# A change to a kernel

A Trainium2 kernel in raw Bass. Each change is traced through the code before it is run; then its result is given, and at the end why.

## The inputs

From the reference program:

~~~python
D_MODEL = 1024
BATCH = 1
SEQ = 1024
DEPTH = 2
GRID_W = 64
CTX_LEN = 256
N_MIXERS = 2
MIXER_MLA = 0
MIXER_CONV = 1
N_HEADS = 8
QK_NOPE = 128
QK_ROPE = 64
V_HEAD = 128
Q_LORA = 256
KV_LORA = 128
CONV_W = 3
D_FF = ((8 * D_MODEL + 3 * 256 - 1) // (3 * 256)) * 256
ROPE_THETA = 10000.0
NORM_EPS = 1e-6
Q_BLOCK = 128
ATTN_SCALE = 1.0 / math.sqrt(QK_NOPE + QK_ROPE)
N_MLA_LAYERS = (DEPTH + N_MIXERS - 1) // N_MIXERS
N_CONV_LAYERS = DEPTH // N_MIXERS
kernel_name = "hybrid_mla_shortconv_dit_block"
_drawn_inputs = setup_inputs
def setup_inputs(seed: int = 0) -> dict:
    key = jax.random.key(seed)
    ks = jax.random.split(key, 24)
    f32 = jnp.float32
    def nrm(k, shape, scale):
        return jax.random.normal(k, shape, f32) * scale
    def gain(k, shape):
        return 1.0 + 0.02 * jax.random.normal(k, shape, f32)
    d = D_MODEL
    return {
        "x": nrm(ks[0], (BATCH, SEQ, d), 1.0),
        "c": nrm(ks[1], (BATCH, d), 1.0),
        "ctx": nrm(ks[2], (BATCH, CTX_LEN, d), 1.0),
        "c_ctx": nrm(ks[3], (d,), 1.0),
        "ada_w": nrm(ks[4], (DEPTH, d, 6 * d), 0.5 * d ** -0.5),
        "ada_b": nrm(ks[5], (DEPTH, 6 * d), 0.02),
        "norm_mix": gain(ks[6], (DEPTH, d)),
        "norm_ffn": gain(ks[7], (DEPTH, d)),
        "mla_w_dq": nrm(ks[8], (N_MLA_LAYERS, d, Q_LORA), d ** -0.5),
        "mla_q_norm": gain(ks[9], (N_MLA_LAYERS, Q_LORA)),
        "mla_w_uq": nrm(ks[10], (N_MLA_LAYERS, Q_LORA, N_HEADS * (QK_NOPE + QK_ROPE)), Q_LORA ** -0.5),
        "mla_w_dkv": nrm(ks[11], (N_MLA_LAYERS, d, KV_LORA + QK_ROPE), d ** -0.5),
        "mla_kv_norm": gain(ks[12], (N_MLA_LAYERS, KV_LORA)),
        "mla_w_ukv": nrm(ks[13], (N_MLA_LAYERS, KV_LORA, N_HEADS * (QK_NOPE + V_HEAD)), KV_LORA ** -0.5),
        "mla_w_o": nrm(ks[14], (N_MLA_LAYERS, N_HEADS * V_HEAD, d), (N_HEADS * V_HEAD) ** -0.5),
        "conv_w_in": nrm(ks[15], (N_CONV_LAYERS, d, 3 * d), d ** -0.5),
        "conv_w": nrm(ks[16], (N_CONV_LAYERS, CONV_W, d), CONV_W ** -0.5),
        "conv_w_out": nrm(ks[17], (N_CONV_LAYERS, d, d), d ** -0.5),
        "ffn_w_gate": nrm(ks[18], (DEPTH, d, D_FF), d ** -0.5),
        "ffn_w_up": nrm(ks[19], (DEPTH, d, D_FF), d ** -0.5),
        "ffn_w_down": nrm(ks[20], (DEPTH, D_FF, d), D_FF ** -0.5),
        "final_norm": gain(ks[21], (d,)),
    }
def setup_inputs(seed=0):
    import zlib
    import numpy as np
    out = dict(_drawn_inputs(seed))
    spreads = {}
    factors = {'ctx': 6.91,
     'norm_mix': 4.946,
     'norm_ffn': 6.331,
     'mla_q_norm': 8.0,
     'mla_kv_norm': 8.0,
     'final_norm': 2.752}
    for name, (base, spread) in spreads.items():
        noise = np.random.default_rng([zlib.crc32(name.encode()), seed]).standard_normal(out[name].shape)
        drawn = base * np.exp(spread * noise) if base else spread * noise
        out[name] = __import__('jax').numpy.asarray(drawn.astype(out[name].dtype))
    for name, factor in factors.items():
        out[name] = (out[name] * factor).astype(out[name].dtype)
    return out
~~~

## The kernel

This version passes the check below. Parts that the changes do not touch are left out, as marked.

~~~python
from collections import defaultdict
from contextlib import ExitStack
import numpy as np
import concourse.bass as bass
from concourse import mybir
F32 = mybir.dt.float32
F32R = mybir.dt.float32r
ALU = mybir.AluOpType
ACT = mybir.ActivationFunctionType
AX_X = mybir.AxisListType.X
P = 128
D = 1024
T = 1024
TC = 256
TK = T + TC
KD = D // P
HT = 512
HEADS = 8
NOPE, ROPE, VH = 128, 64, 128
QL, KVL = 256, 128
QK = QL // P
FF = 2816
FFN_BLOCKS = FF // (2 * P)
CONV_BLOCKS = D // (2 * P)
EPS = 1e-6
SCALE = float(1.0 / np.sqrt(NOPE + ROPE))
KT = TK // P
HW = 2 * P + P + 2 * P
SHIFT1, SCALE1, GATE1, SHIFT2, SCALE2, GATE2 = range(6)
N_PE_MOD = 2 * KD
N_ATT_MOD = 4 * KD
PRO_TILES = 4
W_KV, W_KR, W_Q0, W_Q1 = range(PRO_TILES)
MASK16 = [(p + 16) % 32 for p in range(32)]
COND = 32
SEL_BANK = (4, 5)
def mod_col(layer, group):
    return (layer * 6 + group) * KD
class Counts:
    def __init__(self):
        self.n, self.i, self.per, self.start = defaultdict(int), None, {}, {}
    def add(self, name, k=1):
        self.n[name] += k
    def at(self, name, back=0):
        v = self.n[name] - back
        per = self.per.get(name, 0) if self.i is not None else 0
        return self.i * per + v if per else v
    def enter(self, i, per):
        self.i, self.per, self.start = i, per, dict(self.n)
    def leave(self, passes):
        for name, v in list(self.n.items()):
            rise = v - self.start.get(name, 0)
            assert rise == self.per.get(name, 0), (name, rise)
            self.n[name] = self.start.get(name, 0) + rise * passes
# ... lines 55 to 61 stand in the diff
PARTS_AT = {6: (0,), 7: (1,), 8: (2,), 9: (3,), 0: (4,), 1: (5, 6), 2: (7,), 3: (8,), 4: (9, 10), 5: (11,)}
EXP_AT = {9: 0, 2: 1, 4: 2, 6: 3}
EARLY_PARTS = 4
def group_script(gb, last):
    out = []
    def scores(k):
        group = gb + 2 if k >= 6 else gb + 1
        if last and group > 3:
            return
        for n in PARTS_AT[k]:
            out.append(("S", group, n))
            if n % 3 == 2:
                out.append(("M", group, n // 3))
# ... lines 75 to 83 stand in the diff
                out.append(("X", group, EXP_AT[k]))
        scores(k)
        if k == 0:
# ... lines 87 to 103 stand in the diff
            if k in (0, 4):
                out.append(("F", gb, k // 4))
    return out
def head_parity(gb):
    return 0 if gb % 4 in (1, 2) else 1
def pair_leads(gb):
    return head_parity(gb) == 0
PRE_ITEMS = [("HW", -3, 0), ("UV", -3, 0), ("W", -3, 0), ("R", -3, 0), ("Q", -3, 0)]
FIRST_ITEMS = ([item for n in range(9) for item in
                [("S", 0, n)] + ([("M", 0, n // 3)] if n % 3 == 2 else [])
                + ([("X", 0, n // 3 - 1)] if n % 3 == 0 and n else [])]
               + [("R", -3, 1), ("S", 0, 9), ("S", 0, 10), ("X", 0, 2), ("HW", -1, 0), ("Q", -3, 1), ("S", 0, 11),
                  ("W", -1, 0), ("F", -3, 1), ("M", 0, 3), ("X", 0, 3), ("Q", -1, 0),
                  ("Q", -1, 1)]
               + [("S", 1, 0), ("S", 1, 1), ("S", 1, 2), ("M", 1, 0), ("T", 0, 0), ("X", 1, 0), ("S", 1, 3),
                  ("T", 0, 1)])
QUERY_B_SUM, QUERY_B_ROWS = ("S", 0, 2), ("S", 0, 3)
QUERY_B_DIAG, QUERY_B_LAST = ("M", 0, 0), ("M", 0, 1)
TOK_ORDER = (2, 0, 1)
def ring_items(items):
    return [item for item in items if item[0] in RING_KINDS]
def value_parity(gb):
    return 1 if gb in (0, 3) else 0
J_XA, J_CTX, J_XB, J_QA, J_KVC, J_KVA, J_KVB, J_QB, J_MIX = range(9)
def job_cols(j):
    return TC if j in (J_CTX, J_KVC) else HT
def job_n(j):
    return {J_KVC: KVL, J_KVA: KVL, J_KVB: KVL, J_QA: QL, J_QB: QL}.get(j, D)
def job_banks(j):
    if j in (J_KVB, J_QB):
        return 7, 7
    if j < J_MIX:
        return 6, 7
    if j == J_MIX + 7:
        return 2, 3
    return (0, 1) if j % 2 == 0 else (6, 7)
AFTER = [(mod_col(0, SHIFT2), 2), (mod_col(1, SHIFT1), 3), (mod_col(1, SHIFT2), 4)]
GATES = [mod_col(0, GATE1), mod_col(0, GATE2), mod_col(1, GATE1), mod_col(1, GATE2)]
A, B = 0, 1
def wo_at(n):
    return PRO_TILES + (0, 1, 2, 3, 4, 5, 8, 9)[n]
def f0_at(n):
    return PRO_TILES + (n + 6 if n < 2 else n + 8)
CONV_AT = PRO_TILES + 8 + 6 * FFN_BLOCKS
F1_AT = CONV_AT + 6 + 8 * CONV_BLOCKS - 6
def conv_in_at(n):
    return CONV_AT + n if n < 6 else CONV_AT + 6 + 8 * (n // 6 - 1) + 2 + n % 6
def f1_at(n):
    return F1_AT + n
def pair_tiles(at, blk, f):
    return [("gate", f, at(6 * blk + 2 * f), 2 * f), ("up", f, at(6 * blk + 2 * f + 1), 2 * f + 1)]
def conv_tiles(blk, order):
    slot = {("c", 0): 0, ("x", 0): 1, ("b", 0): 6, ("c", 1): 2, ("x", 1): 3, ("b", 1): 7}
    return [(name, f, conv_in_at(6 * blk + 3 * f + "cxb".index(name)), slot[name, f]) for name, f in order]
def tile_stream():
    out = [(("out", 0, "wo", n), wo_at(n), n) for n in range(HEADS)]
    def block(phase, blk, tiles):
        out.extend(((phase, blk, name, f), at, slot) for name, f, at, slot in tiles)
    block("f0", 0, pair_tiles(f0_at, 0, 0) + pair_tiles(f0_at, 0, 1))
    block("f0", 0, [("down", f, f0_at(4 + f), 4 + f) for f in range(2)])
    for blk in range(CONV_BLOCKS):
        block("conv", blk, [("out", f, CONV_AT + 6 + 8 * blk + f, 4 + f) for f in range(2)])
        if blk < CONV_BLOCKS - 1:
            block("conv", blk + 1,
                  conv_tiles(blk + 1, (("c", 0), ("x", 0), ("c", 1), ("x", 1), ("b", 0), ("b", 1))))
    block("f1", 0, pair_tiles(f1_at, 0, 0) + pair_tiles(f1_at, 0, 1))
    block("f1", 0, [("down", f, f1_at(4 + f), 4 + f) for f in range(2)])
    return out
GATE, UP = 0, 1
WINO = FFN_BLOCKS - 1
KH = KD // 2
PRODUCTS = ((GATE, "A11"), (GATE, "A12"), (UP, "A11"), (UP, "A12"), (GATE, "S2"), (GATE, "S3"), (UP, "S2"),
            (UP, "S3"), (GATE, "S1"), (UP, "S1"), (GATE, "A22"), (UP, "A22"), (GATE, "S4"), (UP, "S4"))
PRODUCTS_END = ((GATE, "A11"), (GATE, "A12"), (UP, "A11"), (UP, "A12"), (GATE, "S2"), (GATE, "S3"), (UP, "S2"),
                (UP, "S3"), (GATE, "A22"), (UP, "A22"), (GATE, "S1"), (UP, "S1"), (GATE, "S4"), (UP, "S4"))
WINO_B = {"A11": "B11", "A12": "B21", "S4": "B22", "A22": "T4", "S1": "T1", "S2": "T2", "S3": "T3"}
SUMS = ("S3", "S1", "S2", "S4")
N_PROD = len(PRODUCTS)
READS = (("C11", GATE), ("C11", UP), ("U2", GATE), ("U3", GATE), ("U2", UP), ("U3", UP), ("U5", GATE), ("C22", GATE),
         ("U5", UP), ("C22", UP), ("C21", GATE), ("C21", UP), ("C12", GATE), ("C12", UP))
# ... lines 184 to 240 left out
QUARTER = (slice(HT, HT + QT), slice(HT + QT, T))
# ... lines 242 to 254 left out
def build(nc, x_t, ctx_t, cc, c_row, ada_pe, ada_rows, vec, consts, rope, head_w, stream, out_t):
# ... lines 256 to 296 left out
    qn_hi, qn_lo = pair("qn", [QK, T], K0 + 20480)
    tab = sb("tab", [2, T], F32, K0 + 36864)
# ... lines 299 to 326 left out
    tok_hi, tok_lo = pair("tok", [KT, P], A0 + 40960)
    olat_hi, olat_lo = pair("olat", [HT], A0 + 51200)
    qa = [pair(f"qa{p}", [T], A0 + 55296 + 12288 * p) for p in range(2)]
    qr = [sb(f"qr{p}", [T], F32R, A0 + 55296 + 12288 * p + 8192) for p in range(2)]
# ... lines 331 to 343 left out
    x = sb("x", [KD, T], F32, K0)
    h = sb("h_hi", [KD, T], F32R, B0), sb("h_lo", [KD, T], F32R, H0 + 2048)
# ... lines 346 to 348 left out
    g_hi, g_lo = pair("g", [2, T], G0)
# ... lines 350 to 357 left out
    zb = [sb(f"zb{f}", [T + 2], F32, X0 + 4096 + 4128 * f) for f in range(2)]
# ... lines 359 to 361 left out
    g_full = [sb("g_full0", [2, T], F32, G0), sb("g_full1", [2, T], F32, G0 + 8192)]
# ... lines 363 to 368 left out
    halves = (slice(0, HT), slice(HT, T))
# ... lines 370 to 428 left out
    HALF = (slice(0, HT), slice(HT, T))
# ... lines 430 to 482 left out
    def _(sp):
# ... lines 484 to 591 left out
        def wino_in(s):
            rows = list(ROWS_OF.get(s, ()))
# ... lines 594 to 610 left out
            for n in ROWS_OF.get(s + 1, ())[:1]:
# ... lines 612 to 642 left out
    def _(pe):
# ... lines 644 to 769 left out
        def ring(kind):
# ... lines 771 to 775 left out
            kinds.append(kind)
# ... lines 777 to 806 left out
        def query_item(kind, k):
            bank = ring(kind)
            if kind == "W":
# ... lines 810 to 814 left out
                turned["W"] = C.n["rd"]
            elif kind == "R":
# ... lines 817 to 819 left out
            else:
                pe.wait_ge(rd, C.at("rd", C.n["rd"] - turned["W"]))
# ... lines 822 to 848 left out
        def item(kind, gb, k, last_pass=False):
            if kind == "S":
                return scores_part(gb, k)
            if kind == "T":
                if k == 0:
                    pe.wait_ge(ex, C.at("ex", C.n["ex"] - tiles_done[gb]))
                bank = ring("T")
# ... lines 856 to 860 left out
            elif kind == "PV":
                if last_pass and gb == 3 and k >= 1 and k <= KD:
# ... lines 863 to 867 left out
                mm3(ps[:, 7, :], (tok_hi, tok_lo), (ALL, k, ALL), (pt_hi, pt_lo),
                    (ALL, (10 * gb + k) % 4, ALL), k == 0, k == KT - 1).then_inc(pv, 1)
# ... lines 870 to 881 left out
            elif kind in ("W", "R", "Q"):
                query_item(kind, k)
        def group(gb, last_pass):
            for kind, group_n, k in group_script(gb, last_pass):
                item(kind, group_n, k, last_pass)
        def enter_groups():
# ... lines 888 to 890 left out
            turned["W"] = 0
        turned["W"] = 0
        pe.wait_ge(bias_set, 1)
        item("W", -3, 0)
# ... lines 895 to 899 left out
        item("R", -3, 0)
        job_sum(J_KVB)
        item("Q", -3, 0)
# ... lines 903 to 909 left out
        for b in TOK_ORDER:
            for t in range(min(4, KT - 4 * b)):
# ... lines 912 to 916 left out
        for entry in FIRST_ITEMS:
            if entry == ("R", -3, 1):
# ... lines 919 to 938 left out
        for gb in range(4):
# ... lines 940 to 970 left out
        def inner(phase, half, turn, order, job_at=()):
# ... lines 972 to 1185 left out
    def _(act):
# ... lines 1187 to 1249 left out
        def ring_out(kind, k, gb, par, group_n):
# ... lines 1251 to 1254 left out
            if kind == "W":
                copy(wa_hi[:].rearrange("p k n -> p (k n)"), ps[:, bank, 0:QK * P]).then_inc(ra, 1)
            elif kind == "Q":
                copy(qa[par][0][:, HALF[k]], ps[:, bank, :]).then_inc(ra, 1)
            elif kind == "R":
# ... lines 1260 to 1264 left out
            elif kind == "T":
# ... lines 1266 to 1278 left out
        def prepare(what, n, half=None):
# ... lines 1280 to 1283 left out
        def head_hi(gb):
            C.add("in_head", 64 if pair_leads(gb) else 16)
            act.wait_ge(in_head, C.at("in_head"))
            used = slice(0, HW if pair_leads(gb) else 3 * P)
# ... lines 1288 to 1297 left out
        def item(kind, gb, k, group_n=0):
# ... lines 1299 to 1306 left out
        def group(gb, last_pass, group_n):
            for kind, turn, k in group_script(gb, last_pass):
                item(kind, turn, k, group_n)
                if kind == "PV":
                    if last_pass and (gb, k) in PREP:
# ... lines 1312 to 1343 left out
        kv_squares(J_KVC, T, 1, 1)
# ... lines 1345 to 1347 left out
        item("W", -3, 0)
# ... lines 1349 to 1355 left out
        item("R", -3, 0)
        job_sqrt(J_KVB)
        item("Q", -3, 0)
# ... lines 1359 to 1363 left out
        for at, b in enumerate(TOK_ORDER):
            n = min(4, KT - 4 * b)
# ... lines 1366 to 1383 left out
        for gb in range(4):
# ... lines 1385 to 1664 left out
    def _(dve):
# ... lines 1666 to 1766 left out
        def ring_lo(kind, k, gb, par):
# ... lines 1768 to 1773 left out
            if kind == "R":
                dve.sem_inc(wait_end, 1)
            if kind == "W":
                lo_part(wa_lo[:].rearrange("p k n -> p (k n)"), ps[:, bank, 0:QK * P],
                        wa_hi[:].rearrange("p k n -> p (k n)")).then_inc(rd, 1)
            elif kind == "R":
                nc.vector.stream_shuffle(qsh[k][:], qsb[k][:], MASK16).then_inc(q_sh, 1)
            elif kind == "T":
# ... lines 1782 to 1787 left out
                C.add("q_rot")
                dve.wait_ge(q_rot, C.at("q_rot"))
            rows = (slice(0, ROPE), slice(ROPE, P))
            full, top, low = qsb[k][rows[par], :], qr[par][rows[par], HALF[k]], qr[par][rows[1 - par], HALF[k]]
            own(nc.vector.tensor_copy(top, full))
            last = lo_part(low, full, top)
            if k == 0 and first:
                last.then_inc(q_first, 1)
            elif k == 0:
                own(last)
            else:
                last.then_inc(q_ready, 1)
        def to_x(d, m, gate):
            half = d % 2
            dve.wait_ge(dn, 8 * d + m + 1)
            if d < 2:
                dve.wait_ge(in_x[m], 16)
            nc.vector.scalar_tensor_tensor(out=x[:, m, HALF[half]], in0=ps[:, out_bank(d, m), :],
                                           scalar=mods[:, gate + m:gate + m + 1], in1=x[:, m, HALF[half]],
                                           op0=ALU.mult, op1=ALU.add).then_inc(xe, 1)
        def low(phase, blk, name, f):
            key = (phase, blk, name, f)
            dst = wo_lo if phase == "out" and f < HEADS // 2 else w_lo
            tile_lo(dst[:, TILE_SLOT[key], :], w_hi[:, TILE_SLOT[key], :], TILE_N[key] % 2)
        def split_head(n, half):
            C.add("o_h")
            dve.wait_ge(o_h, C.at("o_h"))
            at = 1 + 2 * n + half
            lo_part(o_lo[:, at, :], o[:, at, :], o_hi[n // 4, half][:, n % 4, :]).then_inc(gl, 1)
        def prepare(what, n, half=None):
            if what == "wo":
                low("out", 0, "wo", n)
            else:
                split_head(n, half)
        def mods_ready():
            first = slice(N_PE_MOD, N_PE_MOD + N_ATT_MOD - 8)
            dve.wait_ge(mod_out, HEADS // 2 - 1)
            own(nc.vector.tensor_tensor(mods[:, first], mods[:, first], adab[:, first], ALU.add))
            scale_vec(2, mods[:, mod_col(0, SCALE2):mod_col(0, SCALE2) + KD], 1).then_inc(sv_set, 1)
        def head_lo(gb):
            C.add("hw_h")
            dve.wait_ge(hw_h, C.at("hw_h"))
            used = slice(0, HW if pair_leads(gb) else 3 * P)
            lo_part(hw_lo[:, used], hraw[:, used], hw_hi[:, used]).then_inc(hw_l, 1)
        def value_lo(par):
            C.add("uv_h")
            dve.wait_ge(uv_h, C.at("uv_h"))
            lo_part(uv[par][1][:], hraw[:, HW:HW + P], uv[par][0][:]).then_inc(uv_l, 1)
        def row_max(j):
            C.add("s_mm")
            dve.wait_ge(s_mm, C.at("s_mm"))
            own(nc.vector.tensor_reduce(mx_raw[:, j % 2:j % 2 + 1], flat[:, TK * (j % 2):TK * (j % 2 + 1)], AX_X,
                                        ALU.max))
            nc.vector.tensor_scalar(nmax[:, j % 2:j % 2 + 1], mx_raw[:, j % 2:j % 2 + 1], -SCALE, None, ALU.mult)\
                .then_inc(mx, 1)
        def row_inverse(gb):
            C.add("ex", 4)
            dve.wait_ge(ex, C.at("ex"))
            first = 4 * (gb % 2)
            own(nc.vector.reciprocal(rinv[:, first:first + 4], rsum[:, first:first + 4]))
            own(nc.vector.tensor_copy(rinv_hi[:], rinv[:, first:first + 4]))
            nc.vector.tensor_tensor(inv_hi[:], ident[:].unsqueeze(1).broadcast_to([P, 4, P]),
                                    rinv_hi[:].bitcast(F32).unsqueeze(2).broadcast_to([P, 4, P]), ALU.mult)
            own(lo_part(rinv_lo[:], rinv[:, first:first + 4], rinv_hi[:]))
            nc.vector.tensor_tensor(inv_lo[:], ident[:].unsqueeze(1).broadcast_to([P, 4, P]),
                                    rinv_lo[:].unsqueeze(2).broadcast_to([P, 4, P]), ALU.mult).then_inc(ri, 1)
        def value_latent():
            C.add("pv", KT)
            dve.wait_ge(pv, C.at("pv"))
            dve.wait_ge(ra, C.at("ra"))
            C.add("ol_r")
            nc.vector.tensor_tensor(olat[:], ps[:, 7, :], inv_rows[:], ALU.mult).then_inc(ol_r, 1)
        def value_split():
            dve.wait_ge(ol_r, C.at("ol_r"))
            own(nc.vector.tensor_copy(olat_hi[:], olat[:]))
            lo_part(olat_lo[:], olat[:], olat_hi[:]).then_inc(ol_l, 1)
        def item(kind, gb, k):
            if kind == "M":
                row_max(k)
            elif kind == "V":
                row_inverse(gb)
            elif kind == "PV" and k == KT - 1:
                value_latent()
            elif kind in RING_KINDS:
                ring_lo(kind, k, gb, head_parity(gb))
                if kind == "T" and k == 1 and gb > 0:
                    value_split()
            elif kind == "HW":
                head_lo(gb)
            elif kind == "UV":
                value_lo(head_parity(gb))
            elif kind == "F":
                rope_done(k, head_parity(gb), gb == -3)
        def mod_row(gb, k):
            n = 2 * gb + k
            C.add(f"in_mod{k}", 16)
            dve.wait_ge(in_mod[k], C.at(f"in_mod{k}"))
            if n == 0 and (C.i is not None or C.n["mod_out"]):
                dve.wait_ge(mod_out, C.at("mod_out"))
            nc.vector.scalar_tensor_tensor(out=mod_raw[:, k, :], in0=mod_raw[:, k, :], scalar=1.0, in1=row_a[:],
                                           op0=ALU.mult, op1=ALU.mult, accum_out=mod_new[:, n:n + 1])\
                .then_inc(mod_p, 1)
        def group(gb, last_pass):
            for kind, turn, k in group_script(gb, last_pass):
                if kind == "PV":
                    if last_pass and gb >= 2:
                        if gb == 3 and k in MOD_LAST:
                            mod_row(*MOD_LAST[k])
                    elif k in MOD_AT:
                        mod_row(gb, MOD_AT[k])
                    if last_pass and (gb, k) in PREP_LOW:
                        prepare(*PREP_LOW[gb, k])
                    if last_pass and gb == 3 and 2 <= k:
                        to_x(D_OUT, k - 2, GATES[0])
                    if last_pass and (gb, k) == (3, 1):
                        mods_ready()
                item(kind, turn, k)
                if last_pass and (kind, gb, k) == ("PV", 3, KT - 1):
                    value_split()
        lows("a", 0, KD)
        job_diag(J_XA)
        ada_row_out(0, 3)
        both = ada_picked(0)
        own(nc.vector.tensor_tensor(mods[:, KD:2 * KD], both[:, 0, :], adab[:, KD:2 * KD], ALU.add))
        scale_vec(1, mods[:, KD:2 * KD], 0).then_inc(sv_set, 1)
        own(nc.vector.tensor_tensor(ctx_mod[:, KD:2 * KD], both[:, 1, :], adab[:, KD:2 * KD], ALU.add))
        scale_vec(0, ctx_mod[:, KD:2 * KD], 0).then_inc(sv_ctx, 1)
        dve.wait_ge(sv_set, 1)
        scaled_lows("lat", W_Q0, PRO_TILES)
        scaled_lows("lat", W_KV, W_Q0)
        lows("ctx", 0, KD)
        by_rstd(tmp[0][:], 0, J_XA, 1).then_inc(q_t, 1)
        dve.wait_ge(sv_ctx, 1)
        scaled_lows("ctx", W_KV, W_Q0)
        by_rstd(tmp[1][:], 1, J_XA, 2).then_inc(q_t, 1)
        ada_row_out(1, 5)
        job_diag(J_CTX)
        lows("b", 0, 4)
        both = ada_picked(1)
        own(nc.vector.tensor_tensor(cond[:, :, 0], both[:, 0, :], adab[:, 0:KD], ALU.add))
        nc.vector.tensor_tensor(cond[:, :, 1], both[:, 1, :], adab[:, 0:KD], ALU.add).then_inc(shift_set, 1)
        lows("b", 4, KD)
        dve.wait_ge(pj, 4)
        by_rstd(kvf[:, T:TK], 2, J_CTX, 3).then_inc(kv_t, 1)
        by_rstd(rsb[0][:, 0:TC], 3, J_CTX, 4).then_inc(kr_t, 1)
        item("HW", -3, 0)
        item("UV", -3, 0)
        own(nc.vector.memset(olat_hi[:].bitcast(F32), 0.0))
        nc.vector.memset(olat_lo[:].bitcast(F32), 0.0).then_inc(ol_l, 1)
        for t in uv[1]:
            own(nc.vector.memset(t[:].bitcast(F32), 0.0))
        by_rstd(kvf[:, 0:HT], 0, J_XA, 5).then_inc(kv_t, 1)
        dve.wait_ge(bias_sel, 1)
        nc.vector.tensor_copy(bias_sb[:].rearrange("p n j -> p (n j)"),
                              ps[:, SEL_BANK[1], 0:2 * PRO_TILES]).then_inc(bias_set, 1)
        dve.wait_ge(bias_set, 1)
        job_diag(J_XB)
        keys_in(0, 3, J_CTX, 4, 1)
        keys_out(0, T, TC)
        job_diag(J_QA)
        keys_in(1, 1, J_XA, 6, 0)
        item("W", -3, 0)
        job_diag(J_KVC)
        queries(J_QA, 0)
        by_rstd(kvf[:, HT:T], 2, J_XB, 7).then_inc(kv_t, 1)
        job_diag(J_KVA)
        latents(J_KVC, T, 1)
        keys_out(1, 0, HT)
        keys_in(2, 3, J_XB, 8, 0)
        job_diag(J_KVB)
        latents(J_KVA, 0, 0)
        item("R", -3, 0)
        dve.wait_ge(in_tab, 16)
        own(nc.vector.tensor_tensor(rsb[0][:], rsb[0][:], tab[:, 0, HALF[B]], ALU.mult))
        own(nc.vector.tensor_tensor(rsh[0][:], rsh[0][:], tab[:, 1, HALF[B]], ALU.mult))
        own(nc.vector.tensor_tensor(rsb[0][:], rsb[0][:], rsh[0][:], ALU.add))
        item("Q", -3, 0)
        latents(J_KVB, HT, 0)
        keys_out(2, HT, HT)
        nc.vector.memset(mx_raw[:], 0.0).then_inc(ol_r, 1)
        C.n["ol_r"] = 1
        C.n["pv"] = 4
        item("F", -3, 0)
        by_rstd(tmp[0][:], 3, J_XB, 9).then_inc(q_t, 1)
        by_rstd(tmp[1][:], 4, J_XB, 10).then_inc(q_t, 1)
        for at, b in enumerate(TOK_ORDER):
            n = min(4, KT - 4 * b)
            dve.wait_ge(tok_h, at + 1)
            lo_part(tok_lo[:, 4 * b:4 * b + n, :].rearrange("p k n -> p (k n)"), ps[:, 5 + b, 0:n * P],
                    tok_hi[:, 4 * b:4 * b + n, :].rearrange("p k n -> p (k n)")).then_inc(tok_done, 1)
        own(nc.vector.tensor_copy(ones_r[:], ones[:]))
        for entry in FIRST_ITEMS:
            item(*entry)
            if entry == QUERY_B_DIAG:
                job_diag(J_QB)
                queries_scaled()
            if entry == QUERY_B_LAST:
                queries_split()
        dve.wait_ge(silu_done, 2)
        passes = HEADS // 2 - 1
        with dve.Fori(0, passes) as i:
            C.enter(i, {"ra": RING_PASS, "s_mm": 16, "ex": 16, "hw_h": 2, "uv_h": 2, "q_rot": 2, "pv": 40, "ol_r": 4,
# ... lines 1990 to 1994 left out
        for gb in range(4):
# ... lines 1996 to 2088 left out
        def part(s, what, mat):
            dve.wait_ge(prod, product_n(s, mat, READ_OF[what]) + 1)
            at = product_bank(s, mat, READ_OF[what])
            f, cols = CORNER_F.get(what), HALF[CORNER_HALF.get(what, 0)]
# ... lines 2093 to 2120 left out
        def row_f_at(s, n):
            for row in ROWS_OF.get(s, ())[n:n + 1]:
# ... lines 2123 to 2450 left out
    def _(pool):
# ... lines 2452 to 2472 left out
        def group(gb, last_pass):
            for kind, _, k in group_script(gb, last_pass):
                if kind == "R":
                    rotate_queries(k)
        rotate_queries(0)
        for kind, _, k in FIRST_ITEMS:
            if kind == "R":
# ... lines 2480 to 2486 left out
        for gb in range(4):
# ... lines 2488 to 2511 left out
def kernel(x, c, ctx, c_ctx, ada_w, ada_b, norm_mix, norm_ffn, mla_w_dq, mla_q_norm, mla_w_uq, mla_w_dkv,
# ... lines 2513 to 2521 left out
    def per_feature(a):
        return np.asarray(a).reshape(-1, P).T
# ... lines 2524 to 2555 left out
    token = np.arange(T)
# ... lines 2557 to 2562 left out
    arrays = {
        "x_t": np.asarray(x)[0].T, "ctx_t": np.asarray(ctx)[0].T, "cc": cc, "c_row": np.asarray(c)[0],
        "ada_pe": cols(ada_w[0][:, :2 * D]), "ada_rows": np.concatenate([rows(ada_w[0][:, 2 * D:].T), rows(ada_w[1].T)]),
# ... lines 2566 to 2570 left out
    out_t = nc.dram_tensor("out_t", (D, T), F32, kind="ExternalOutput").ap()
    build(nc, *aps, out_t)
    result = run_bass_kernel_spmd(nc, [arrays], core_ids=[0]).results[0]["out_t"]
    return np.ascontiguousarray(result.T)[None]
~~~

## The check

Each version is built for the chip and then run in the instruction-level simulator with its race detector on. The run must end, and the outputs must be finite and agree with the reference within bounds. A version can fail by a data race, a semaphore race, a deadlock, NaN or inf, wrong values, a read of memory that it has not written, or a refusal by the build. The simulator fills memory that was never written with NaN and refuses most reads of bytes that still belong to an earlier tile.

## Change 1, to the kernel above

~~~diff
--- before.py
+++ after.py
@@ -55,7 +55,8 @@
         self.i = None
 RING_KINDS = ("T", "OH", "B", "W", "R", "Q")
 SPLIT_KINDS = {"T", "W", "Q"}
-QUERY_STAGE = (("W", 0), ("R", 0), ("R", 1), ("Q", 0), ("Q", 1))
+LEAD_AT = {3: (("W", 0), ("R", 0)), 5: (("R", 1),), 7: (("Q", 0),), 9: (("Q", 1),)}
+FOLLOW_AT = {3: (("W", 0),), 7: (("Q", 0),), 9: (("Q", 1),)}
 NORM_AT = {4: 0, 8: 1, 12: 2}
 MOD_AT = {5: 0, 7: 1}
 MOD_LAST = {1: (2, 0), 3: (2, 1), 5: (3, 0), 7: (3, 1)}
@@ -75,9 +76,10 @@
     for k in range(KT):
         if k > 0:
             out.append(("PV", gb, k))
-        group, at = (gb, k + 2) if k + 2 < KT else (gb + 1, k + 2 - KT)
-        if not (last and group > 3):
-            out.append(("T", group, at))
+        for n in (k + 2, k + 3) if k % 2 == 0 else ():
+            group, at = (gb, n) if n < KT else (gb + 1, n - KT)
+            if not (last and group > 3):
+                out.append(("T", group, at))
         if k in EXP_AT:
             group = gb + 2 if k == 9 else gb + 1
             if not (last and group > 3):
@@ -87,17 +89,15 @@
             out.append(("PV", gb, 0))
         if k == 1:
             out.append(("OH", gb, 0))
-        if k == 4:
+        if k == 5:
             out.append(("B", gb, 0))
         if k == 2:
             out.append(("V", gb, 0))
         if gb % 2 == 1 and not last:
             if k == 1:
                 out.append(("HW", gb, 0))
-            if 4 <= k <= 8:
-                kind, half = QUERY_STAGE[k - 4]
-                if kind != "R" or pair_leads(gb):
-                    out.append((kind, gb, half))
+            for kind, half in (LEAD_AT if pair_leads(gb) else FOLLOW_AT).get(k, ()):
+                out.append((kind, gb, half))
         if gb % 2 == 0 and not (last and gb == 2):
             if k == 3:
                 out.append(("UV", gb, 0))
~~~

### Trace

1. Hunks, in order.
 - Hunk 1 replaces `QUERY_STAGE` by `LEAD_AT` and `FOLLOW_AT`. It touches ring items W, R, Q (`wa_hi`/`wa_lo`, `qsb`, `qsh`, `qa`) and semaphores `ra`, `rd`, `q_sh`, `q_rot`.
 - Hunk 2 emits T items in pairs at even k instead of one per k. It touches `pt_hi`/`pt_lo` slots, the ring banks, and every action keyed to a T item.
 - Hunk 3 moves B from k = 4 to k = 5 (`inv_rows`, ring) and takes the query items from the new tables.
 PE, ACT, DVE and Pool regenerate their order from the one `group_script`.

2. Query counts. Old lead order (gb = 1) was W, R0, R1, Q0, Q1 at k = 4..8; new is W, R0 at 3, R1 at 5, Q0 at 7, Q1 at 9. The follower (gb = 3) was W, Q0, Q1 and still is, at 3, 7, 9. Per-pass totals are unchanged, so the totals entered by `C.enter` (`RING_PASS`, `q_rot` 2) stay met. No use of `QUERY_STAGE` appears in the printed code outside the replaced lines; some lines are left out.

3. Does Q1 at k = 9 still precede its users? `F` comes in the following even group at k = 0 and k = 4, after k = 9. Scores in group 2 switch at k = 6 to group `gb + 2` = 4, which needs `qa[0]`; Q1 in group 1 comes before. Are old readers of `qa[0]` gone? Group 1's parts end at k = 5 of gb = 0, before gb = 1, k = 7. Both directions hold in script order.

4. Does R0 at k = 3 overwrite `qsb` too early? The follower's `rope_done` reads `qsb[k]` at k = 0 and k = 4 of gb = 0. R0 comes at k = 3 of gb = 1, several ring items later on the DVE. `rope_done(1)` at gb = 0, k = 4 is followed on the DVE by T6, T7 and later split items, whose `rd` counts release banks to the PE before R0 can be produced. The exact ACT waits of the R branch are left out; the visible order gives no fault.

5. W to Q: `turned["W"] = C.n["rd"]`, then `pe.wait_ge(rd, C.at("rd", C.n["rd"] - turned["W"]))`. The back count is taken from the running count, so the extra T items between W and Q shift both terms alike. This closes.

6. T order with KT = 10.
 - k = 0: T2, T3. k = 2: T4, T5. k = 4: T6, T7. k = 6: T8, T9. k = 8: T(gb+1, 0), T(gb+1, 1).
 - Old: k = 8 gave T(gb+1, 0) and k = 9 gave T(gb+1, 1).
 The per-group count is ten either way. In the last pass with gb = 3, group 4 is skipped in both versions.

7. `pt` slots, from `(10 * gb + k) % 4`. For gb = 0, T0..T3 fill 0..3 before PV0. T4 and T5 at k = 2 need slots 0 and 1, read by PV0 and PV1; both precede. At k = 8, T(1,0) and T(1,1) take slots 2 and 3, read by PV6 and PV7; both precede. T(1,2) and T(1,3) at the next k = 0 take slots 0 and 1, read by PV8 and PV9; both precede. No cycle follows from the slots. The slot-free wait of the ACT T branch is left out, so its value is unchecked.

8. Probabilities. T(gb+1, 0) waits for its group's exponentials; X(gb+1, 3) is at k = 6, before k = 8. X(gb+2, 0) at k = 9 follows T(gb, 9), now at k = 6. This is safer than before.

9. B at k = 5. `row_inverse` (V, k = 2) precedes it. `value_latent` at PV k = 9 waits `ra` at the DVE's running count, which includes a B at k = 5. `inv_rows` is ready in time.

10. Actions keyed to T. The DVE `item` holds `if kind == "T" and k == 1 and gb > 0:` with `value_split()`, where `gb` is the item's own group (`item(kind, turn, k)`). Also `elif kind == "PV" and k == KT - 1:` with `value_latent()`. Where does T(gb+1, 1) stand against PV(gb, 9)?
 - Old: at k = 9 the script appends PV(gb, 9) first and then T(gb+1, 1). So `value_latent` writes `olat`, raises `ol_r`, and the split follows.
 - New: T(gb+1, 1) is appended at k = 8, one iteration ahead of PV(gb, 9). So `value_split` runs before `value_latent`.

11. Does a wait hold the early split back? `value_split` has `dve.wait_ge(ol_r, C.at("ol_r"))`. The increment `C.add("ol_r")` is in `value_latent`, not yet traced at that point.
 - First trip, gb = 0: the prologue's `nc.vector.memset(mx_raw[:], 0.0).then_inc(ol_r, 1)` and `C.n["ol_r"] = 1` give a target of 1, already met. The split copies `olat` before any `value_latent`.
 - Next, gb = 1: the target is 2, raised by group 0's `value_latent`. The split at T(2,1) takes group 0's latent; group 1's comes after it.
 - Middle passes: one group late every time, across the pass boundary too.
 The wait therefore passes and blocks nothing.

12. Who consumes the split? `OH` at k = 1 of the next group is the output-head item, paired with `ol_l`. The prologue zeroes `olat_hi` and `olat_lo` and raises `ol_l` once, which serves the first dummy OH. OH in gb = 1 should use group 0's latent but gets whatever the split at gb = 0, k = 8 found. OH in gb = 2 gets group 0's latent instead of group 1's. In the last pass the added `value_split` after PV(3, 9) splits group 3 correctly, but group 2's latent is overwritten in `olat` without ever being split. Head outputs land under the wrong group.

13. Does this become a hang or a race instead? The `ol_l` increments stay one per split, so PE waits are met. The early rewrite of `olat_hi` at k = 8 against OH at k = 1 is separated by later ring items, whose PE results the DVE consumes in between. `value_latent` rewrites `olat` after the split on the same DVE queue; its wait on `pv` is for later PE work, so a race between the two is not settled here. No cycle appears.

14. What does the first early split read? `olat` is a full-precision buffer whose allocation is left out. No printed line writes it before `value_latent`; the memsets cover only `olat_hi` and `olat_lo`. If its bytes were never written, NaN or an unwritten read is met first. This kernel lays many buffers over the same addresses (`x` at K0, `tab` at K0 + 36864, several at A0 offsets), so leftover prologue bytes are quite possible, which would be finite. The address cannot be settled from the printed lines.

15. Weighing. The certain fault on every schedule is the split running one group ahead of its latent. The waits are satisfied, so it is silent, and attention outputs are attached to the wrong query halves and heads. Wrong values is the main forecast; a NaN or unwritten read at the very first split is the alternative if `olat` lies on untouched bytes.

Verdict before the run: it gives wrong values (chance of passing: 4 in 100).

### Result

The version read memory that it had not written, or went out of bounds.

~~~text
RuntimeError: Attempt to read data for sbuf tensor olat_139 (id: 96) accessed memory that's potentially conflicting with
  - bias_row_115 (line 260, 
~~~

## Trying a fix

Steps 10, 11 and 14 found it: the early `value_split` passes its `ol_r` wait and reads `olat` before any `value_latent`. The message names that read of `olat_139` (id 96), over bytes of `bias_row_115` (line 260); it is cut there. The split must follow its own group's latent.

~~~diff
--- before.py
+++ after.py
@@ -1871,6 +1871,4 @@
             elif kind in RING_KINDS:
                 ring_lo(kind, k, gb, head_parity(gb))
-                if kind == "T" and k == 1 and gb > 0:
-                    value_split()
             elif kind == "HW":
                 head_lo(gb)
@@ -1903,5 +1901,5 @@
                         mods_ready()
                 item(kind, turn, k)
-                if last_pass and (kind, gb, k) == ("PV", 3, KT - 1):
+                if kind == "PV" and k == KT - 1:
                     value_split()
         lows("a", 0, KD)
~~~

Each group now splits its latent right after `value_latent` in every pass, so the first read of `olat` follows its write and `OH` gets the previous group's latent. Four splits per pass keep the `ol_l` total, and the `pv` wait orders the old `OH` before the rewrite. The paired T items stay. The risk is a left-out ring or slot wait that assumed the old item order, including the pass end that now closes with Q. Chance of passing: 80 in 100.

The patched version passed the check.

The pass confirms that a split placed straight after its own `value_latent` suffices; the two hunks ran only together, and the patched version was not run on a chip. The patch cures the fault and keeps the T pairs and the moved `B` and query items. It gives up the T item that stood on the DVE between latent and split before the change. The forecast's risk about left-out waits was a guess, and the check raised nothing there. The `OH` branches of the engines are left out as well, so that the `pv` wait covers the old `OH` is read from the script's order alone.

## Why change 1 failed

The deciding rule is the check's own: most reads of bytes that still belong to an earlier tile are refused. The early `own(nc.vector.tensor_copy(olat_hi[:], olat[:]))` makes such a read, and a wait on a count that is already met gives it no order after the latent.

Before the change the script protected these lines: `T(gb+1, 1)` was appended at k = 9, after `PV(gb, 9)`, so the target of the split's wait included that latent's own `ol_r` increment.

A chip would be harmed too (not run): the code's wait is already met, so stale bytes, and then latents one group late, would reach the heads.

The trace in hindsight. Steps 10 to 12 reached the cause; step 14 misjudged how it shows. It noted "No printed line writes it before `value_latent`", then reasoned that "leftover prologue bytes are quite possible, which would be finite", and step 15 ranked wrong values first. The check states that never-written memory is NaN and that most reads of bytes that still belong to an earlier tile are refused, so here leftovers do not get through as finite numbers. Both cases of step 14 make the first split, at gb = 0, k = 8, a read of unwritten or foreign bytes. It precedes any comparison with the reference, so the address of `olat` was not needed to rank wrong values below such a read.

Step 4 has a false detail: it puts T6 and T7 after `rope_done(1)` at gb = 0, k = 4. The script appends both earlier in that same k, ahead of `out.append(("F", gb, k // 4))`; the T items that follow are T8 and T9 at k = 6. R0 still comes later, in gb = 1, so the slip plays no part in the failure.

The misplaced group latents of step 12 are the same fault, and the patched version does not have them.

To carry over. When a schedule change moves an item that triggers a side action, check that the action still follows its producer and that its wait counts that producer. If the first trip reads a buffer nobody has written, forecast the refused read before the wrong values.
